# A change to a kernel

A Trainium2 kernel in raw Bass. Each change is traced through the code before it is run; then its result is given, and at the end why.

## The inputs

From the reference program:

~~~python
D_MODEL = 1024
BATCH = 1
SEQ = 512
DEPTH = 2
CHUNK = 64
HEAD_DIM = 64
ATTN_WIDTH = D_MODEL // 2
N_Q_HEADS = ATTN_WIDTH // HEAD_DIM
N_KV_HEADS = 2
GQA_GROUP = N_Q_HEADS // N_KV_HEADS
WINDOW = 128
WINDOW_CHUNKS = WINDOW // CHUNK
POOL_WIDTH = D_MODEL - ATTN_WIDTH
POOL_WINDOWS = (2, 4, 8, 16)
N_POOL_GROUPS = len(POOL_WINDOWS)
POOL_GROUP_WIDTH = POOL_WIDTH // N_POOL_GROUPS
NUM_BUCKETS = 32
MAX_DISTANCE = 128
D_FF = (8 * D_MODEL + 3 * 256 - 1) // (3 * 256) * 256
IN_WIDTH = N_Q_HEADS * HEAD_DIM + 2 * N_KV_HEADS * HEAD_DIM + POOL_WIDTH
EPS = 1e-6
NEG = -1e30
kernel_name = "hybrid_swa_sink_pool_trunk"
_drawn_inputs = setup_inputs
def setup_inputs(seed: int = 0) -> dict:
    key = jax.random.key(seed)
    ks = jax.random.split(key, 14)
    f = jnp.float32
    nrm = lambda k, shape, s: jax.random.normal(k, shape, f) * s
    return {
        "x": nrm(ks[0], (BATCH, SEQ, D_MODEL), 1.0),
        "w_in": nrm(ks[1], (DEPTH, D_MODEL, IN_WIDTH), D_MODEL ** -0.5),
        "w_o": nrm(ks[2], (DEPTH, D_MODEL, D_MODEL), D_MODEL ** -0.5),
        "attn_sink": nrm(ks[3], (DEPTH, N_Q_HEADS), 0.5),
        "rel_bias": nrm(ks[4], (NUM_BUCKETS, N_Q_HEADS), 0.5),
        "pool_w": nrm(ks[5], (DEPTH, N_POOL_GROUPS, POOL_GROUP_WIDTH, POOL_GROUP_WIDTH), POOL_GROUP_WIDTH ** -0.5),
        "pool_scale": 1.0 + nrm(ks[6], (DEPTH, POOL_WIDTH), 0.05),
        "norm_mix": 1.0 + nrm(ks[7], (DEPTH, D_MODEL), 0.05),
        "norm_ffn": 1.0 + nrm(ks[8], (DEPTH, D_MODEL), 0.05),
        "w_gate": nrm(ks[9], (DEPTH, D_MODEL, D_FF), D_MODEL ** -0.5),
        "w_up": nrm(ks[10], (DEPTH, D_MODEL, D_FF), D_MODEL ** -0.5),
        "w_down": nrm(ks[11], (DEPTH, D_FF, D_MODEL), D_FF ** -0.5),
        "norm_final": 1.0 + nrm(ks[12], (D_MODEL,), 0.05),
    }
def setup_inputs(seed=0):
    import zlib
    import numpy as np
    out = dict(_drawn_inputs(seed))
    spreads = {}
    factors = {'attn_sink': 8.0}
    for name, (base, spread) in spreads.items():
        noise = np.random.default_rng([zlib.crc32(name.encode()), seed]).standard_normal(out[name].shape)
        drawn = base * np.exp(spread * noise) if base else spread * noise
        out[name] = __import__('jax').numpy.asarray(drawn.astype(out[name].dtype))
    for name, factor in factors.items():
        out[name] = (out[name] * factor).astype(out[name].dtype)
    return out
~~~

## The kernel

This version passes the check below. Parts that the changes do not touch are left out, as marked.

~~~python
from contextlib import ExitStack
import numpy as np
import concourse.bass as bass
from concourse import mybir
F32 = mybir.dt.float32
F32R = mybir.dt.float32r
ALU = mybir.AluOpType
ACT = mybir.ActivationFunctionType
AX_X = mybir.AxisListType.X
P = 128
S = 512
D = 1024
L = 2
KT = D // P
CH = 64
NC = S // CH
HD = 64
NQ = 8
WIN = 128
NB = 32
POOL_W = (2, 4, 8, 16)
NG = len(POOL_W)
PAD = 16
FF = 2816
FT = FF // P
FH = FT // 2
IN_W = 1280
EPS = 1e-6
NEG = -1e30
REL = CH + WIN - 1
NT = NQ // 2
# ... lines 32 to 34 left out
FREE = 2
def bucket_table():
    rel = np.arange(REL) - (WIN - 1)
    half, exact = NB // 2, NB // 4
# ... lines 39 to 42 left out
    return (np.arange(NB)[:, None] == b[None, :]).astype(np.float32)
def pool_counts():
    t = np.arange(1, PAD + 1, dtype=np.float32)
    return (np.float32(1) / np.minimum(t[None, :], np.array(POOL_W, np.float32)[:, None])).astype(np.float32)
def build(nc, x, w_in, w_o, attn_sink, rel_bias, pool_w, pool_scale, norm_mix, norm_ffn,
          w_gate, w_up, w_down, norm_final, onehot, inv_counts, identity, out):
    ctx = ExitStack()
    with ctx:
        def sb(name, shape, dt=F32):
            return ctx.enter_context(nc.sbuf_tensor(name, shape, dt))
        def sem(name):
            return ctx.enter_context(nc.semaphore(name))
        ctx.enter_context(nc.allow_non_contiguous_dma(reason="small parameters, once"))
        xT = sb("xT", [P, KT, S])
        x_hi = sb("x_hi", [P, KT, S], F32R)
        x_lo = sb("x_lo", [P, KT, S], F32R)
        a_hi = sb("a_hi", [P, FH, S], F32R)
        a_lo = sb("a_lo", [P, FH, S], F32R)
        raw = sb("raw", [P, 2, FH * P])
        w_hi = sb("w_hi", [P, 2, FH * P], F32R)
        w_lo = sb("w_lo", [P, 2, FH * P], F32R)
        square = sb("square", [P, 2, S])
        square_sum = sb("square_sum", [P, S])
# ... lines 66 to 72 stand in the diff
        x_tok = work[:, 0:S // P * D].rearrange("p (t d) -> p t d", d=D)
        gate, sig, silu, act = (work[:, i * S:(i + 1) * S] for i in range(4))
        qT = work[:, 0:NT * S].rearrange("p (c t q) -> p c t q", t=NT, q=CH)
        score = work[:, NT * S:(NT + 2) * S].rearrange("p (c j k) -> p c j k", j=NT, k=WIN)
        prob = work[:, (NT + 2) * S:(NT + 2 + N_PROB) * S].rearrange("p (c j k) -> p c j k", j=NT, k=WIN)
        kT = sb("kT", [P, CH + S])
        vT = sb("vT", [P, CH + S])
        v_band = sb("v_band", [P, NC, P])
        bias = sb("bias", [P, NT, WIN])
        bias_first = sb("bias_first", [P, NT, WIN])
        probT = sb("probT", [P, 2, S])
        neg_max = sb("neg_max", [P, NC, NT])
        row_max = sb("row_max", [P, NC, NT])
        sink_arg = sb("sink_arg", [P, NC, NT])
        sink_exp = sb("sink_exp", [P, NC, NT])
        row_sum = sb("row_sum", [P, NC, NT])
        denom = sb("denom", [P, NC, NT])
        inv_denom = sb("inv_denom", [P, NC, NT])
        pool_in = sb("pool_in", [P, PAD + S])
        win_a = sb("win_a", [P, PAD + S])
# ... lines 93 to 96 left out
        ident = sb("ident", [P, P])
        eps = sb("eps", [P, 1])
        onehot_sb = sb("onehot_sb", [NB, REL])
        rel_sb = sb("rel_sb", [NB, NQ])
        rel_cols = sb("rel_cols", [NB, NQ, CH])
        bias_rows = sb("bias_rows", [P, NT, REL])
        inv_cnt = sb("inv_cnt", [P, NG, PAD])
        N_MIX = L * KT
        N_GAINS = (2 * L + 1) * KT
        N_COLS = N_GAINS + L * NG
        mix_rows = sb("mix_rows", [N_MIX, P])
        param_rows = sb("param_rows", [N_COLS - N_MIX, P])
        param_cols = sb("param_cols", [P, N_COLS])
        gains = param_cols[:, 0:N_GAINS]
        scales = param_cols[:, N_GAINS:N_COLS]
        pool_w_sb = sb("pool_w_sb", [P, L, NG, P])
        sinks = sb("sinks", [P, L, NQ])
        sink_rows = sb("sink_rows", [P, L, NT])
        neg_sink = sb("neg_sink", [P, L, NT])
        pool_wl = sb("pool_wl", [P, NG, P])
        bias_dram = nc.dram_tensor("bias_scratch", (P * NT * REL,), F32)
        def bank(name):
            return ctx.enter_context(nc.psum_tensor(name, [P, S], F32))
        acc = [bank("acc0"), bank("acc1")]
        ps_norm = bank("ps_norm")
        ps_pair = ctx.enter_context(nc.psum_tensor("ps_pair", [P, 2, S], F32))
        ps_score = [ps_pair[:, 0, :], ps_pair[:, 1, :]]
# ... lines 124 to 129 stand in the diff
        ident_loaded = sem("ident_loaded")
        mix_rows_loaded = sem("mix_rows_loaded")
        rows_loaded = sem("rows_loaded")
        bias_params_loaded = sem("bias_params_loaded")
# ... lines 134 to 139 stand in the diff
        bias_rows_psum = sem("bias_rows_psum")
        bias_rows_ready = sem("bias_rows_ready")
        bias_stored = sem("bias_stored")
        bias_loaded = sem("bias_loaded")
        x_turned = sem("x_turned")
        waits_passed = sem("waits_passed")
        loaded = [sem("loaded0"), sem("loaded1")]
        hi_split = sem("hi_split")
        lo_split = sem("lo_split")
        unit_done = sem("unit_done")
        acc_read = sem("acc_read")
        x_updated = sem("x_updated")
        x_hi_ready = sem("x_hi_ready")
        x_split = sem("x_split")
        squared = sem("squared")
        square_added = sem("square_added")
        sum_ready = sem("sum_ready")
        rms_ready = sem("rms_ready")
        rstd_ready = sem("rstd_ready")
# ... lines 159 to 198 left out
        assert sum(IN_DMAS[1::2]) == slot_before_o
        N_PARAMS = 3
        GROUPS = tuple(reversed(range(NG)))
        POOL_U = U_IN - NG
# ... lines 203 to 205 left out
        DIFF_STEP = (4, 6, 7, 8)
# ... lines 207 to 211 left out
        def ds1(i):
            return i if isinstance(i, int) else bass.ds(i, 1)
        def column(t, i):
            return t[:, i:i + 1] if isinstance(i, int) else t[:, bass.ds(i, 1)]
        early_acc = [ps_probT, ps_o]
        def apart(e):
            e.sem_inc(waits_passed, 1)
        def load_x(e, i):
            cols = slice(i * D // 4, (i + 1) * D // 4)
            e.dma_start(x_tok[:, :, cols], x[0].rearrange("(t p) d -> p t d", p=P)[:, :, cols]).then_inc(x_loaded[i], 16)
# ... lines 222 to 226 left out
        def _(sp):
            def load(n, slot, tiles, pairs):
                sp.wait_ge(hi_split, n + 1)
                sp.wait_ge(lo_split, n + 1)
                apart(sp)
                for dst, src in pairs:
                    sp.dma_start(dst, src).then_inc(loaded[slot], 16)
# ... lines 234 to 237 left out
            with sp.Fori(0, L) as l:
                w_l = w_in[bass.ds(l, 1)].rearrange("o (k p) n -> p (o k) n", p=P)
# ... lines 240 to 251 left out
                w_l = w_o[bass.ds(l, 1)]
                with sp.Fori(0, U_O // 2) as i:
                    for s in range(2):
                        v = slot_view(s, KT)
                        cols = bass.ds(i * (2 * P) + s * P, P)
# ... lines 257 to 259 left out
                        pairs += [(v[:, NT:KT, :], w_l[:, NT * P:D, cols].rearrange("o (t p) n -> p (o t) n", p=P))]
                        load(l * UL + i * 2 + (O0 + s), s, KT, pairs)
                for half in range(2):
                    with sp.Fori(0, FH) as f:
                        for s, w in enumerate((w_gate, w_up)):
                            src = w[bass.ds(l, 1), :, bass.ds(f * P + half * FH * P, P)]
                            load(l * UL + f * 2 + (F0[half] + s), s, KT,
                                 [(slot_view(s, KT), src.rearrange("o (k p) n -> p (o k) n", p=P))])
                    with sp.Fori(0, U_DN // 2) as i:
                        for s in range(2):
                            src = w_down[bass.ds(l, 1), half * FH * P:(half + 1) * FH * P,
                                         bass.ds(i * (2 * P) + s * P, P)]
                            load(l * UL + i * 2 + (D0[half] + s), s, FH,
                                 [(slot_view(s, FH), src.rearrange("o (k p) n -> p (o k) n", p=P))])
            for h in range(2):
                for tt in range(S // P):
                    sp.wait_ge(y_tok[tt % 2], h * S // P // 2 + tt // 2 + 1)
                    sp.dma_start(out[0, tt * P:(tt + 1) * P, h * S:(h + 1) * S],
                                 x_tok[:, tt, h * S:(h + 1) * S]).then_inc(out_stored, 16)
# ... lines 279 to 284 stand in the diff
                load_x(a, i)
            for at, src in ((0, norm_ffn.rearrange("l (k p) -> (l k) p", p=P)),
                            (N_MIX, norm_final.rearrange("(k p) -> k p", p=P)),
                            (N_GAINS - N_MIX, pool_scale.rearrange("l (g e) -> (l g) e", e=P))):
# ... lines 289 to 299 stand in the diff
                a.activation(w_hi[:, slot, 0:tiles * P], raw[:, slot, 0:tiles * P], ACT.Copy).then_inc(hi_split, 1)
            def x_post(event, tile, gain_row):
                a.activation(x_hi[:, ds1(tile), :], xT[:, ds1(tile), :], ACT.Copy,
                             scale=column(gains, gain_row * KT + tile)).then_inc(x_hi_ready, 1)
            def x_square(event, tile, slot):
                n = event * KT + tile
                a.wait_ge(square_added, n + 1)
                apart(a)
                a.activation(square[:, slot, :], xT[:, ds1(tile), :], ACT.Square).then_inc(squared, 1)
            def root(event):
                a.wait_ge(sum_ready, event + 1)
                a.activation(rms[:, :], ps_norm[:, :], ACT.Sqrt, scale=1.0 / D, bias=eps[:, 0:1]).then_inc(rms_ready, 1)
            a.wait_ge(const_set, 1)
            a.wait_ge(cols_ready, 1)
            def first_hi(k):
                a.wait_ge(x_updated, k + 1)
# ... lines 316 to 327 stand in the diff
            a.dma_start(bias_dram.ap().rearrange("(p n) -> p n", p=P),
                        bias_rows[:, :, :].rearrange("p j n -> p (j n)")).then_inc(bias_stored, 16)
# ... lines 330 to 341 stand in the diff
                def next_in(u):
                    split_hi(n0 + u, u % 2, KT, lc + sum(IN_DMAS[u % 2:u + 1:2]))
# ... lines 344 to 349 stand in the diff
                    n = l * NC + c
                    a.wait_ge(neg_max_ready, n + 1)
                    if c >= N_PROB:
                        a.wait_ge(probs_turned, n + 1 - N_PROB)
                    for j in range(NT):
                        a.activation(prob[:, c % N_PROB, j, :], score[:, c % 2, j, :], ACT.Exp,
                                     bias=neg_max[:, c, j:j + 1], accum_out=row_sum[:, c, j:j + 1])
                    a.wait_ge(sink_arg_ready, n + 1)
                    a.activation(sink_exp[:, c, :], sink_arg[:, c, :], ACT.Exp).then_inc(probs_ready, 1)
                def probs_out(c):
                    n = l * NC + c
                    a.wait_ge(probs_turned, n + 1)
                    if c >= 2:
                        a.wait_ge(heads_done, n - 1)
                    a.activation(probT[:, c % 2, :], ps_probT[:, :], ACT.Copy).then_inc(probT_ready, 1)
                def heads_out(c):
                    n = l * NC + c
                    a.wait_ge(heads_done, n + 1)
                    a.activation(a_hi[:, 0:NT, c * CH:(c + 1) * CH],
                                 ps_o[:, 0:NT * CH].rearrange("p (t q) -> p t q", t=NT), ACT.Copy).then_inc(heads_hi, 1)
                def pool_out(i):
                    a.wait_ge(pool_mapped, l * NG + i + 1)
                    apart(a)
                    a.activation(a_hi[:, NT + GROUPS[i], :], ps_pool[:, :], ACT.Copy,
                                 scale=column(scales, l * NG + GROUPS[i])).then_inc(pool_hi, 1)
# ... lines 375 to 389 left out
                def o_pair(i, last):
                    for s in range(2):
                        if last:
# ... lines 393 to 395 left out
                        a.wait_ge(acc_read, n0 + i * 2 + (O0 + s + 1 + FREE))
# ... lines 397 to 404 left out
                def glu_pair(half, f, split_next, last=False):
                    before = slot_before_ffn + half * U_FFN // 2
                    at = n0 + f * 2 + (F0[half] + 2)
                    def split(s):
                        split_hi(at + s, s, FH if last else KT, lc + f + (before + 2))
                    if split_next:
                        split(0)
                    a.wait_ge(acc_read, at + (FREE - 1))
                    a.activation(sig, gate, ACT.Sigmoid).then_inc(sig_ready, 1)
                    if split_next and not last:
                        split(1)
                    a.wait_ge(acc_read, at + FREE)
                    a.activation(a_hi[:, ds1(f), :], act, ACT.Copy).then_inc(act_hi, 1)
                    if split_next and last:
                        split(1)
                def down_pair(half, i, last):
                    before = slot_before_ffn + half * U_FFN // 2 + FH
                    for s in range(2):
                        if not last:
# ... lines 424 to 428 left out
                        if half == 1:
                            a.wait_ge(acc_read, n0 + i * 2 + (D0[half] + s + 1 + FREE))
                            x_post(l * 2 + 2, i * 2 + s, l + 1)
                            x_square(l * 2 + 2, i * 2 + s, s)
                def down(half):
                    with a.Fori(0, U_DN // 2 - 1) as i:
                        down_pair(half, i, False)
                    down_pair(half, U_DN // 2 - 1, True)
                for half in range(2):
                    if half == 0:
                        glu_pair(0, 0, False)
                    with a.Fori(1 - half, FH - 1) as f:
                        glu_pair(half, f, True)
                    glu_pair(half, FH - 1, True, last=True)
                    if half == 0:
                        down(0)
                with a.If(l < L - 1):
                    down(1)
            n0 = (L - 1) * UL
            for u in range(U_DN):
# ... lines 449 to 455 stand in the diff
            a.activation(rms_tok[:, :], ps_norm[:, 0:S // P], ACT.Sqrt, scale=1.0 / D, bias=eps[:, 0:1]).then_inc(token_rms, 1)
            a.wait_ge(token_rstd, 1)
            for h in range(2):
                for tt in range(1, S // P, 2):
                    a.wait_ge(y_turned, h * S // P + tt + 1)
                    a.activation(x_tok[:, tt, h * S:(h + 1) * S], y_banks[h][tt], ACT.Copy,
                                 scale=rstd_tok[:, tt:tt + 1]).then_inc(y_tok[1], 1)
# ... lines 463 to 478 stand in the diff
                                w_hi[:, slot, 0:tiles * P].bitcast(F32), ALU.subtract).then_inc(lo_split, 1)
            def add_square(event, tile, slot):
                n = event * KT + tile
                p.wait_ge(squared, n + 1)
                p.wait_ge(square_added, n + FREE)
                p.tensor_tensor(square_sum[:, :], square_sum[:, :], square[:, slot, :], ALU.add).then_inc(square_added, 1)
            def add_first_squares(event):
                if not isinstance(event, int) or event:
                    p.wait_ge(sum_ready, event)
# ... lines 488 to 495 stand in the diff
            for k in range(2, KT):
                add_square(0, k, k % 2)
            with p.Fori(0, L) as l:
                n0 = l * UL
                for u in range(2, POOL_U + 2):
                    split_lo(n0 + u, u % 2, KT)
                ws = l * WINDOW_STEPS
                def window(i, e):
                    if e == 1:
                        p.wait_ge(pairs_summed, l * NG + i + 1)
                    else:
                        p.wait_ge(window_step, ws + sum(GROUPS[:i]) + e - 1)
                    src, dst = (win_a, win_b)[(e - 1) % 2], (win_a, win_b)[e % 2]
                    p.tensor_tensor(dst[:, PAD:PAD + S], src[:, PAD:PAD + S], src[:, PAD - (1 << e):PAD + S - (1 << e)],
                                    ALU.add).then_inc(window_step, 1)
                def scale_probs(c):
                    n = l * NC + c
                    p.wait_ge(inv_denom_ready, n + 1)
                    p.tensor_tensor(prob[:, c % N_PROB, :, :], prob[:, c % N_PROB, :, :],
                                    inv_denom[:, c, :].unsqueeze(2).to_broadcast([P, NT, WIN]), ALU.mult).then_inc(probs_scaled, 1)
# ... lines 516 to 522 left out
                split_lo(n0 + POOL_U + 2 + NG - 1, 1, KT)
# ... lines 524 to 535 left out
                def glu_pair(half, f, last):
                    for s in range(2):
                        split_lo(n0 + f * 2 + (F0[half] + 2 + s), s, FH if last else KT)
                def down_pair(half, i, last):
                    for s in range(2):
                        split_lo(n0 + i * 2 + (D0[half] + 2 + s), s, KT if last else FH)
                        if half == 1:
                            if last:
# ... lines 544 to 548 left out
                    with p.Fori(1, U_DN // 2 - 1) as i:
                        down_pair(half, i, False)
                    down_pair(half, U_DN // 2 - 1, True)
                for half in range(2):
                    with p.Fori(0, FH - 1) as f:
                        glu_pair(half, f, False)
                    glu_pair(half, FH - 1, True)
                    if half == 0:
                        down(0)
                with p.If(l < L - 1):
                    down(1)
            for u in range(U_DN - 1):
                if u + FREE < U_DN:
                    split_lo((L - 1) * UL + D0[1] + 2 + u, u % 2, FH)
                if u == 1:
                    add_first_squares(2 * L)
                elif u > 1:
                    add_square(2 * L, u, u % 2)
        @block.tensor
        def _(pe):
# ... lines 569 to 592 stand in the diff
            def unit(n, slot, tiles, hi, lo, ready=None, order=None, part=None, bank=None, read_to=None):
                order = order or list(range(tiles))
                lo_k, hi_k = part or (0, tiles)
                bank = acc[slot] if bank is None else bank
                if lo_k == 0:
                    unit_waits(n, read_to)
                for at in range(lo_k, hi_k):
                    k = order[at]
                    if ready:
                        ready(k)
                    cols = slice(k * P, (k + 1) * P)
                    terms = ((w_hi, hi), (w_hi, lo), (w_lo, hi))
                    for m, (w, r) in enumerate(terms):
                        mm = pe.matmul(bank[:, :], w[:, slot, cols], r[:, k, :],
                                       start=(at == 0 and m == 0), stop=(at == tiles - 1 and m == 2))
                if hi_k == tiles:
                    mm.then_inc(unit_done, 1)
            def first_pairs(n, event, sum_in):
                x_ready = lambda k: pe.wait_ge(x_split, event * KT + k + 1)
                for i in range(4):
                    for part in ((0, KT // 2), (KT // 2, KT)):
                        unit(n + i, i % 2, KT, x_hi, x_lo, part=part, ready=None if i else x_ready,
                             bank=early_acc[i] if i < 2 else None, read_to=n + i - 4 if i >= 2 else None)
                        if i == sum_in and part[0] == 0:
# ... lines 617 to 622 stand in the diff
                    def ready(k):
                        pe.wait_ge(act_split, l * (2 * FH) + half * FH + k + 1)
                    for s in range(2):
                        unit(l * UL + i * 2 + (D0[half] + s), s, FH, a_hi, a_lo, ready=ready if first and s == 0 else None)
                down_pair(0, True)
                with pe.Fori(1, U_DN // 2) as i:
                    down_pair(i, False)
            with pe.Fori(0, L) as l:
# ... lines 631 to 637 stand in the diff
                mm.then_inc(v_turned, 1)
                for u in range(4, POOL_U):
                    unit(n0 + u, u % 2, KT, x_hi, x_lo)
                def scores(c):
                    n = l * NC + c
                    if c == 0:
                        pe.wait_ge(acc_read, n0 + (U_IN - NG + FREE))
                        pe.wait_ge(v_band_ready, l + 1)
                    else:
                        pe.wait_ge(scores_biased, n)
                    for j in range(NT):
                        g, t = j // 2, 2 * (j % 2)
                        part = slice(g * HD, (g + 1) * HD)
                        mm = pe.matmul(ps_score[g][:, (j % 2) * WIN:(j % 2 + 1) * WIN], qT[part, c, t:t + 2, :].rearrange("d t q -> d (t q)"),
                                       kT[part, c * CH:c * CH + WIN], start=True, stop=True)
                    mm.then_inc(scores_done, 1)
                def turn_probs(c):
                    n = l * NC + c
                    pe.wait_ge(probs_scaled, n + 1)
                    if c:
                        pe.wait_ge(probT_ready, n)
                    for j in range(NT):
                        mm = pe.transpose(ps_probT[:, j * P:(j + 1) * P], prob[:, c % N_PROB, j, :], ident[:, :])
                    mm.then_inc(probs_turned, 1)
                def values(c):
# ... lines 663 to 666 left out
                    for g in range(2):
                        mm = pe.matmul(ps_o[g * HD:(g + 1) * HD, 0:2 * P], v_band[:, c, g * HD:(g + 1) * HD],
                                       probT[:, c % 2, g * 2 * P:(g + 1) * 2 * P], start=True, stop=True)
                    mm.then_inc(heads_done, 1)
                def map_pool(i):
                    n = l * NG + i
# ... lines 673 to 677 left out
                    pe.matmul(ps_pool[:, :], pool_wl[:, GROUPS[i], :], pool_d[:, :], start=True, stop=True).then_inc(pool_mapped, 1)
                def pool_ready(k):
                    if k >= NT:
                        pe.wait_ge(pool_split, l * NG + GROUPS.index(k - NT) + 1)
# ... lines 682 to 709 left out
                for s in range(2):
                    if s == 1:
                        o_part(1, (3, 4))
                    for t in range(NT):
                        for w in (w_hi, w_lo):
                            pe.matmul(acc[s][:, :], w[:, s, t * P:(t + 1) * P], a_hi[:, t, :], start=False, stop=False)
                    if s == 0:
                        pe.wait_ge(heads_split, l * NC + NC)
                    for t in range(NT):
                        mm = pe.matmul(acc[s][:, :], w_hi[:, s, t * P:(t + 1) * P], a_lo[:, t, :], start=False, stop=(t == NT - 1))
                    mm.then_inc(unit_done, 1)
# ... lines 721 to 735 left out
                with pe.If(l < L - 1):
                    down(l, 1)
            down(L - 1, 1)
            def turn_y(h, tt):
                for k in range(KT // 2):
                    mm = pe.transpose(y_banks[h][tt][:, k * P:(k + 1) * P],
                                      xT[:, h * KT // 2 + k, tt * P:(tt + 1) * P], ident[:, :])
                mm.then_inc(y_turned, 1)
            pe.wait_ge(y_ready, KT // 2)
            for tt in range(S // P):
                turn_y(0, tt)
            pe.wait_ge(square_added, 2 * L * KT + KT - 1 + FREE)
            pe.wait_ge(squared, 2 * L * KT + KT)
            for t in range(S // P):
                pe.matmul(ps_norm[:, t:t + 1], square_sum[:, t * P:(t + 1) * P], ones[:, 0:1], start=True, stop=False)
                mm = pe.matmul(ps_norm[:, t:t + 1], square[:, 1, t * P:(t + 1) * P], ones[:, 0:1], start=False, stop=True)
            mm.then_inc(token_sums, 1)
            pe.wait_ge(y_ready, KT)
            for tt in range(S // P):
                if tt == S // P - 1:
                    pe.wait_ge(y_tok[0], 1)
                turn_y(1, tt)
        @block.vector
        def _(v):
            v.sem_inc(acc_read, FREE)
            def x_lo_part(event, tile, gain_row):
                v.wait_ge(x_hi_ready, event * KT + tile + 1)
# ... lines 763 to 782 stand in the diff
            for h in range(2):
                part = slice(h * CH, (h + 1) * CH)
                v.tensor_copy(sink_rows[part, :, :], s2[part, :, :, h]).then_inc(setup_dve, 1)
            v.wait_ge(setup_dve, 2)
            v.tensor_scalar(neg_sink[:, :, :], sink_rows[:, :, :], -1.0, None, ALU.mult).then_inc(setup_dve, 1)
            def invert_rms(event):
                v.wait_ge(rms_ready, event + 1)
                v.reciprocal(rstd[:, :], rms[:, :]).then_inc(rstd_ready, 1)
                v.wait_ge(rstd_ready, event + 1)
                apart(v)
            def x_add(n, slot, tile):
                v.wait_ge(unit_done, n + 1 + FREE)
                v.tensor_tensor(xT[:, ds1(tile), :], acc[slot][:, :], xT[:, ds1(tile), :], ALU.add).then_inc(acc_read, 1)
            def times_rstd(n, bank, dst, chunks=False):
                v.wait_ge(unit_done, n + 1 + FREE)
                src, r = bank[:, :], rstd[:, :]
                if chunks:
                    src, r = (t.rearrange("p (c q) -> p c q", q=CH) for t in (src, r))
                v.tensor_tensor(dst, src, r, ALU.mult).then_inc(acc_read, 1)
            with v.Fori(0, L) as l:
                n0 = l * UL
                e0 = l * 2
                v.tensor_copy(pool_wl[:, :, :], pool_w_sb[:, bass.ds(l, 1), :, :].rearrange("p o g e -> p (o g) e")).then_inc(pool_wl_ready, 1)
                invert_rms(e0)
                times_rstd(n0, early_acc[0], kT[:, CH:CH + S])
                times_rstd(n0 + 1, early_acc[1], vT[:, CH:CH + S])
                for t in range(NT):
                    times_rstd(n0 + 2 + t, acc[t % 2], qT[:, :, t, :], chunks=True)
                    if t == 1:
                        v.wait_ge(v_turned, l + 1)
                        for h in range(2):
                            last = v.tensor_copy(v_band[:, h * NT:(h + 1) * NT, :].rearrange("p c d -> p (c d)"), ps_score[h])
                        last.then_inc(v_band_ready, 1)
                def biased(c):
# ... lines 817 to 820 left out
                    v.scalar_tensor_tensor(score[:, c % 2, :, :].rearrange("p (g t) k -> p g (t k)", g=2), ps_pair[:, :, 0:2 * WIN],
                                           HD ** -0.5, (bias_first if c == 0 else bias)[:, :, :].rearrange("p (g t) k -> p g (t k)", g=2),
# ... lines 823 to 826 left out
                    v.scalar_tensor_tensor(neg_max[:, c, :], row_max[:, c, :], -1.0,
                                           neg_sink[:, bass.ds(l, 1), :].rearrange("p o j -> p (o j)"),
                                           ALU.mult, ALU.min).then_inc(neg_max_ready, 1)
                    v.wait_ge(neg_max_ready, n + 1)
                    v.tensor_tensor(sink_arg[:, c, :], sink_rows[:, bass.ds(l, 1), :].rearrange("p o j -> p (o j)"),
# ... lines 832 to 838 left out
                def heads_lo(c):
                    v.wait_ge(heads_hi, l * NC + c + 1)
                    cols = slice(c * CH, (c + 1) * CH)
                    v.tensor_tensor(a_lo[:, 0:NT, cols], ps_o[:, 0:NT * CH].rearrange("p (t q) -> p t q", t=NT),
                                    a_hi[:, 0:NT, cols].bitcast(F32), ALU.subtract).then_inc(heads_split, 1)
                def pool_in_and_pairs(i):
                    if i:
                        v.wait_ge(pool_d_ready, l * NG + i)
                    times_rstd(n0 + POOL_U + i, acc[i % 2], pool_in[:, PAD:PAD + S])
                    v.wait_ge(acc_read, n0 + (POOL_U + i + 1 + FREE))
                    v.tensor_tensor(win_a[:, PAD:PAD + S], pool_in[:, PAD:PAD + S], pool_in[:, PAD - 1:PAD + S - 1],
                                    ALU.add).then_inc(pairs_summed, 1)
                def pool_diff(i):
                    g = GROUPS[i]
                    n = l * NG + i
                    total = (win_a, win_b)[g % 2]
                    if g:
                        v.wait_ge(window_step, l * WINDOW_STEPS + sum(GROUPS[:i + 1]))
                    else:
                        v.wait_ge(pairs_summed, n + 1)
                    if i:
                        v.wait_ge(pool_mapped, n)
                    v.scalar_tensor_tensor(pool_d[:, PAD:S], total[:, 2 * PAD:PAD + S], 1.0 / POOL_W[g],
                                           pool_in[:, 2 * PAD:PAD + S], ALU.mult, ALU.subtract)
                    v.tensor_tensor(head_mean[:, :], total[:, PAD:2 * PAD], inv_cnt[:, g, :], ALU.mult).then_inc(head_mean_ready, 1)
                    v.wait_ge(head_mean_ready, n + 1)
                    v.tensor_tensor(pool_d[:, 0:PAD], head_mean[:, :], pool_in[:, PAD:2 * PAD], ALU.subtract).then_inc(pool_d_ready, 1)
                def pool_lo(i):
                    g = GROUPS[i]
                    v.wait_ge(pool_hi, l * NG + i + 1)
                    v.scalar_tensor_tensor(a_lo[:, NT + g, :], ps_pool[:, :], column(scales, l * NG + g),
                                           a_hi[:, NT + g, :].bitcast(F32), ALU.mult, ALU.subtract).then_inc(pool_split, 1)
                v.wait_ge(bias_loaded, 64)
                v.wait_ge(const_set, 1)
                for c in range(STEPS):
                    if c >= 4:
                        heads_lo(c - 4)
                    if c < NC:
# ... lines 877 to 882 stand in the diff
                        if c == DIFF_STEP[i] and i < NG - 1:
# ... lines 884 to 891 stand in the diff
                        x_lo_part(e0 + 1, i * 2 + s, ffn_gain(l))
                with v.Fori(0, U_O // 2) as i:
                    o_pair(i)
                invert_rms(e0 + 1)
                def glu_pair(half, f, banks):
                    n = l * (2 * FH) + f + half * FH
                    times_rstd(n0 + f * 2 + F0[half], banks[0], gate)
                    v.wait_ge(sig_ready, n + 1)
                    v.tensor_tensor(silu, gate, sig, ALU.mult).then_inc(silu_ready, 1)
                    v.wait_ge(silu_ready, n * 2 + 1)
                    v.tensor_tensor(silu, silu, rstd[:, :], ALU.mult).then_inc(silu_ready, 1)
                    v.wait_ge(silu_ready, n * 2 + 2)
                    v.wait_ge(unit_done, n0 + f * 2 + (F0[half] + 2 + FREE))
                    v.tensor_tensor(act, banks[1][:, :], silu, ALU.mult).then_inc(acc_read, 1)
                    v.wait_ge(act_hi, n + 1)
                    v.tensor_tensor(a_lo[:, ds1(f), :], act, a_hi[:, ds1(f), :].bitcast(F32),
                                    ALU.subtract).then_inc(act_split, 1)
                def down(half):
                    with v.Fori(0, U_DN // 2) as i:
# ... lines 911 to 914 left out
                for half in range(2):
                    if half == 0:
                        glu_pair(0, 0, early_acc)
                    with v.Fori(1 - half, FH) as f:
                        glu_pair(half, f, acc)
                    if half == 0:
                        down(0)
                with v.If(l < L - 1):
                    down(1)
            for u in range(U_DN):
# ... lines 925 to 927 left out
                v.tensor_scalar(xT[:, u, :], xT[:, u, :], column(gains, 2 * L * KT + u), None, ALU.mult).then_inc(y_ready, 1)
# ... lines 929 to 931 left out
            for h in range(2):
                for tt in range(0, S // P, 2):
                    v.wait_ge(y_turned, h * S // P + tt + 1)
                    v.tensor_scalar(x_tok[:, tt, h * S:(h + 1) * S], y_banks[h][tt], rstd_tok[:, tt:tt + 1], None,
                                    ALU.mult).then_inc(y_tok[0], 1)
_INS = ["x", "w_in", "w_o", "attn_sink", "rel_bias", "pool_w", "pool_scale", "norm_mix", "norm_ffn",
        "w_gate", "w_up", "w_down", "norm_final"]
def kernel(**inputs):
# ... lines 940 to 943 left out
    data |= {"onehot": bucket_table(), "inv_counts": pool_counts(), "identity": np.eye(P, dtype=np.float32)}
# ... lines 945 to 950 left out
~~~

## The check

Each version is built for the chip and then run in the instruction-level simulator with its race detector on. The run must end, and the outputs must be finite and agree with the reference within bounds. A version can fail by a data race, a semaphore race, a deadlock, NaN or inf, wrong values, a read of memory that it has not written, or a refusal by the build. The simulator fills memory that was never written with NaN and refuses most reads of bytes that still belong to an earlier tile.

## Change 1, to the kernel above

~~~diff
--- before.py
+++ after.py
@@ -66,7 +66,7 @@
         rms = sb("rms", [P, S])
         rstd = sb("rstd", [P, S])
         rms_tok = sb("rms_tok", [P, S // P])
-        root_warm = sb("root_warm", [P, 1])
+        table_warm = sb("table_warm", [P, 2])
         rstd_tok = sb("rstd_tok", [P, S // P])
         N_PROB = 3
         work = sb("work", [P, (NT + 2 + N_PROB) * S])
@@ -124,6 +124,11 @@
         ps_probT = bank("ps_probT")
         ps_o = bank("ps_o")
         ps_pool = bank("ps_pool")
+        x_banks = [acc[0][:, :], acc[1][:, :], ps_score[0], ps_score[1]]
+        bias_banks = [ps_norm, ps_pool]
+        BIAS_COLS = 224
+        params_psum = ps_pool[:, 2 * BIAS_COLS:2 * BIAS_COLS + N_COLS]
+        assert REL <= BIAS_COLS
         y_banks = [[ps_score[0], ps_score[1], ps_probT[:, :], ps_o[:, :]],
                    [ps_pool[:, :], acc[0][:, :], acc[1][:, :], ps_score[0]]]
         x_loaded = [sem(f"x_loaded{i}") for i in range(4)]
@@ -134,6 +139,7 @@
         params_loaded = sem("params_loaded")
         cols_turned = sem("cols_turned")
         cols_ready = sem("cols_ready")
+        eps_set = sem("eps_set")
         const_set = sem("const_set")
         setup_dve = sem("setup_dve")
         bias_cols_ready = sem("bias_cols_ready")
@@ -279,6 +285,7 @@
             sp.wait_ge(out_stored, 16 * 2 * (S // P))
         @block.scalar
         def _(a):
+            a.sem_inc(hi_split, FREE)
             a.dma_start(mix_rows[:, :], norm_mix.rearrange("l (k p) -> (l k) p", p=P)).then_inc(mix_rows_loaded, 16)
             a.dma_start(ident[:, :], identity).then_inc(ident_loaded, 16)
             for i in range(2, 4):
@@ -289,11 +296,8 @@
                 a.dma_start(param_rows[at:at + src.shape[0], :], src).then_inc(rows_loaded, 16)
             a.dma_start(onehot_sb[:, :], onehot).then_inc(bias_params_loaded, 16)
             a.dma_start(rel_sb[:, :], rel_bias).then_inc(bias_params_loaded, 16)
-            for dst, src in ((inv_cnt[:, :, :], inv_counts.partition_broadcast(P)),
-                             (sinks[:, :, :], attn_sink.partition_broadcast(P)),
-                             (pool_w_sb[:, :, :, :], pool_w.rearrange("l g c e -> c l g e"))):
-                a.dma_start(dst, src).then_inc(params_loaded, 16)
-            a.sem_inc(hi_split, FREE)
+            a.wait_ge(eps_set, 1)
+            a.activation(table_warm[:, 0:1], eps[:, :], ACT.Copy)
             def split_hi(n, slot, tiles, load_count):
                 a.wait_ge(loaded[slot], load_count * 16)
                 a.wait_ge(unit_done, n + 1)
@@ -316,12 +320,19 @@
                 x_post(0, k, 0)
             for k in range(KT):
                 first_hi(k)
-                if k == 1:
+                if k == 2:
                     split_hi(0, 0, KT, 1)
                 if 2 <= k < 6:
                     x_square(0, k - 2, k % 2)
                 if k == 3:
+                    a.wait_ge(bias_params_loaded, 32)
+                    a.activation(rel_cols[:, :, :], rel_sb[:, :].unsqueeze(2).to_broadcast([NB, NQ, CH]),
+                                 ACT.Copy).then_inc(bias_cols_ready, 1)
                     split_hi(1, 1, KT, 1)
+                    for dst, src in ((inv_cnt[:, :, :], inv_counts.partition_broadcast(P)),
+                                     (sinks[:, :, :], attn_sink.partition_broadcast(P)),
+                                     (pool_w_sb[:, :, :, :], pool_w.rearrange("l g c e -> c l g e"))):
+                        a.dma_start(dst, src).then_inc(params_loaded, 16)
             x_square(0, 4, 0)
             x_square(0, 5, 1)
             a.wait_ge(bias_rows_ready, 1)
@@ -330,12 +341,6 @@
             x_square(0, 6, 0)
             x_square(0, 7, 1)
             a.wait_ge(cols_ready, 2)
-            a.wait_ge(bias_stored, 16)
-            row = NT * REL
-            for dst, key in ((bias, 0), (bias_first, CH)):
-                for h in range(2):
-                    shifted = bass.AP(bias_dram, h * CH * row + CH - 1 + key, [[row - 1, CH], [REL, NT], [1, WIN - key]])
-                    a.dma_start(dst[h * CH:(h + 1) * CH, :, key:WIN], shifted).then_inc(bias_loaded, 16)
             with a.Fori(0, L) as l:
                 n0 = l * UL
                 lc = l * slot_layer
@@ -344,6 +349,13 @@
                 next_in(2)
                 next_in(3)
                 root(l * 2)
+                with a.If(l < 1):
+                    a.wait_ge(bias_stored, 16)
+                    row = NT * REL
+                    for dst, key in ((bias, 0), (bias_first, CH)):
+                        for h in range(2):
+                            shifted = bass.AP(bias_dram, h * CH * row + CH - 1 + key, [[row - 1, CH], [REL, NT], [1, WIN - key]])
+                            a.dma_start(dst[h * CH:(h + 1) * CH, :, key:WIN], shifted).then_inc(bias_loaded, 16)
                 for u in range(4, POOL_U + 2):
                     next_in(u)
                 def exps(c):
@@ -449,7 +461,7 @@
                 if u + FREE < U_DN:
                     split_hi(n0 + D0[1] + 2 + u, u % 2, FH, L * slot_layer - U_DN // 2 + u // 2 + 2)
                 elif u == U_DN - 1:
-                    a.activation(root_warm[:, :], eps[:, :], ACT.Sqrt)
+                    a.activation(table_warm[:, 1:2], eps[:, :], ACT.Sqrt)
                 a.wait_ge(acc_read, n0 + D0[1] + u + 1 + FREE)
                 x_square(2 * L, u, u % 2)
             a.wait_ge(token_sums, 1)
@@ -463,16 +475,16 @@
         @block.gpsimd
         def _(g_):
             p = g_
+            p.sem_inc(lo_split, FREE)
+            p.sem_inc(square_added, FREE)
+            p.memset(eps[:, :], EPS).then_inc(eps_set, 1)
             p.memset(ones[:, :], 1.0)
-            p.memset(eps[:, :], EPS)
             p.memset(kT[:, 0:CH], 0.0)
             p.memset(vT[:, 0:CH], 0.0)
             p.memset(pool_in[:, 0:PAD], 0.0)
             p.memset(win_a[:, 0:PAD], 0.0)
             p.memset(win_b[:, 0:PAD], 0.0)
             p.memset(bias_first[:, :, 0:CH], NEG).then_inc(const_set, 1)
-            p.sem_inc(lo_split, FREE)
-            p.sem_inc(square_added, FREE)
             def split_lo(n, slot, tiles):
                 p.wait_ge(hi_split, n + 1 + FREE)
                 p.tensor_tensor(w_lo[:, slot, 0:tiles * P], raw[:, slot, 0:tiles * P],
@@ -488,8 +500,6 @@
                     apart(p)
                 p.wait_ge(squared, event * KT + 2)
                 p.tensor_tensor(square_sum[:, :], square[:, 0, :], square[:, 1, :], ALU.add).then_inc(square_added, 2)
-            p.wait_ge(bias_params_loaded, 32)
-            p.tensor_copy(rel_cols[:, :, :], rel_sb[:, :].unsqueeze(2).to_broadcast([NB, NQ, CH])).then_inc(bias_cols_ready, 1)
             split_lo(0, 0, KT)
             add_first_squares(0)
             split_lo(1, 1, KT)
@@ -569,24 +579,23 @@
             pe.sem_inc(unit_done, FREE)
             pe.wait_ge(ident_loaded, 16)
             pe.wait_ge(mix_rows_loaded, 16)
-            pe.transpose(ps_pool[:, 0:N_MIX], mix_rows[:, :], ident[0:N_MIX, 0:N_MIX]).then_inc(cols_turned, 1)
+            pe.transpose(params_psum[:, 0:N_MIX], mix_rows[:, :], ident[0:N_MIX, 0:N_MIX]).then_inc(cols_turned, 1)
             for k in range(KT):
                 if k % 2 == 0:
                     pe.wait_ge(x_loaded[k // 2], 16)
-                if k >= 2:
-                    pe.wait_ge(x_updated, k - 1)
+                if k >= 4:
+                    pe.wait_ge(x_updated, k - 3)
                 for tt in range(S // P):
-                    mm = pe.transpose(acc[k % 2][:, tt * P:(tt + 1) * P], x_tok[:, tt, k * P:(k + 1) * P], ident[:, :])
+                    mm = pe.transpose(x_banks[k % 4][:, tt * P:(tt + 1) * P], x_tok[:, tt, k * P:(k + 1) * P], ident[:, :])
                 mm.then_inc(x_turned, 1)
-                if k == 5:
-                    pe.wait_ge(bias_cols_ready, 1)
-                    for j in range(NT):
-                        mm = pe.matmul(ps_score[j // 2][:, (j % 2) * 256:(j % 2) * 256 + REL],
-                                       rel_cols[:, 2 * j:2 * j + 2, :].rearrange("b h q -> b (h q)"), onehot_sb[:, :],
-                                       start=True, stop=True)
-                    mm.then_inc(bias_rows_psum, 1)
             pe.wait_ge(rows_loaded, 16 * 3)
-            pe.transpose(ps_pool[:, N_MIX:N_COLS], param_rows[:, :], ident[0:N_COLS - N_MIX, 0:N_COLS - N_MIX]).then_inc(cols_turned, 1)
+            pe.transpose(params_psum[:, N_MIX:N_COLS], param_rows[:, :], ident[0:N_COLS - N_MIX, 0:N_COLS - N_MIX]).then_inc(cols_turned, 1)
+            pe.wait_ge(bias_cols_ready, 1)
+            for j in range(NT):
+                mm = pe.matmul(bias_banks[j // 2][:, (j % 2) * BIAS_COLS:(j % 2) * BIAS_COLS + REL],
+                               rel_cols[:, 2 * j:2 * j + 2, :].rearrange("b h q -> b (h q)"), onehot_sb[:, :],
+                               start=True, stop=True)
+            mm.then_inc(bias_rows_psum, 1)
             def unit_waits(n, read_to=None):
                 pe.wait_ge(lo_split, n + 1 + FREE)
                 pe.wait_ge(acc_read, n + 1 if read_to is None else read_to + 1 + FREE)
@@ -617,6 +626,7 @@
                             sum_squares(event)
             def sum_squares(event):
                 pe.wait_ge(square_added, event * KT + KT + FREE)
+                pe.wait_ge(bias_rows_ready, 1)
                 pe.matmul(ps_norm[:, :], ones[:, :], square_sum[:, :], start=True, stop=True).then_inc(sum_ready, 1)
             def down(l, half):
                 def down_pair(i, first):
@@ -631,7 +641,6 @@
                 n0 = l * UL
                 e0 = l * 2
                 first_pairs(n0, e0, 2)
-                pe.wait_ge(bias_rows_ready, 1)
                 pe.wait_ge(acc_read, n0 + (2 + FREE))
                 for c in range(NC):
                     mm = pe.transpose(ps_score[c // 4][:, (c % 4) * P:(c % 4 + 1) * P], vT[:, c * CH:c * CH + WIN], ident[:, :])
@@ -763,20 +772,20 @@
                 v.scalar_tensor_tensor(x_lo[:, ds1(tile), :], xT[:, ds1(tile), :], column(gains, gain_row * KT + tile),
                                        x_hi[:, ds1(tile), :].bitcast(F32), ALU.mult, ALU.subtract).then_inc(x_split, 1)
             v.wait_ge(cols_turned, 1)
-            v.tensor_copy(param_cols[:, 0:N_MIX], ps_pool[:, 0:N_MIX]).then_inc(cols_ready, 1)
+            v.tensor_copy(param_cols[:, 0:N_MIX], params_psum[:, 0:N_MIX]).then_inc(cols_ready, 1)
             v.wait_ge(cols_ready, 1)
             for k in range(KT + 1):
                 if k < KT:
                     v.wait_ge(x_turned, k + 1)
-                    v.tensor_copy(xT[:, k, :], acc[k % 2][:, :]).then_inc(x_updated, 1)
+                    v.tensor_copy(xT[:, k, :], x_banks[k % 4]).then_inc(x_updated, 1)
                 if k:
                     x_lo_part(0, k - 1, 0)
             v.wait_ge(bias_rows_psum, 1)
             for j in range(NT):
-                last = v.tensor_copy(bias_rows[:, j, :], ps_score[j // 2][:, (j % 2) * 256:(j % 2) * 256 + REL])
+                last = v.tensor_copy(bias_rows[:, j, :], bias_banks[j // 2][:, (j % 2) * BIAS_COLS:(j % 2) * BIAS_COLS + REL])
             last.then_inc(bias_rows_ready, 1)
             v.wait_ge(cols_turned, 2)
-            v.tensor_copy(param_cols[:, N_MIX:N_COLS], ps_pool[:, N_MIX:N_COLS]).then_inc(cols_ready, 1)
+            v.tensor_copy(param_cols[:, N_MIX:N_COLS], params_psum[:, N_MIX:N_COLS]).then_inc(cols_ready, 1)
             v.wait_ge(cols_ready, 2)
             v.wait_ge(params_loaded, 16 * N_PARAMS)
             s2 = sinks[:, :, :].rearrange("p l (j h) -> p l j h", h=2)
@@ -877,6 +886,8 @@
                         biased(c)
                     if 1 <= c <= NC:
                         normaliser(c - 1)
+                    if c == DIFF_STEP[NG - 1]:
+                        pool_diff(NG - 1)
                     if c in MAP_STEP:
                         pool_lo(MAP_STEP.index(c))
                     for i in range(NG):
@@ -884,8 +895,6 @@
                             pool_diff(i)
                         if c == PAIRS_STEP[i]:
                             pool_in_and_pairs(i)
-                    if c == DIFF_STEP[NG - 1]:
-                        pool_diff(NG - 1)
                 def o_pair(i):
                     for s in range(2):
                         x_add(n0 + i * 2 + (O0 + s), s, i * 2 + s)
~~~

### Trace

1. Hunks in order.
 - `root_warm` becomes `table_warm` [P, 2], 4 more bytes per partition.
 - New names `x_banks`, `bias_banks`, `params_psum`; new semaphore `eps_set`.
 - ACT: `sem_inc(hi_split, FREE)` goes first, the parameter DMAs move to k == 3, and a warm-up Copy of `eps` is added.
 - ACT: the first `split_hi` moves to k == 2, and `rel_cols` is now filled by ACT.
 - ACT: the four bias loads move into `a.If(l < 1)`.
 - Pool: `sem_inc`s go first, `eps` is set first, and the `rel_cols` copy is removed.
 - PE: x transposes rotate over four banks, parameter transposes go to `params_psum`, and bias matmuls go to `ps_norm` and `ps_pool`; the `bias_rows_ready` wait moves.
 - DVE: matching reads, and `pool_diff(NG - 1)` moves forward within its step.

2. Bank extents. Bias rows take columns 0 to 190 and 224 to 414, since REL = 64 + 128 - 1 = 191. N_COLS = 5*8 + 2*4 = 48, so `params_psum` is columns 448 to 495 of `ps_pool`. No overlap, and both end before 512. The matmul of j = 1 starts with `start=True` in the bank holding j = 0. The Trainium skill (PSUM) says such a start clears written-bits of the bank, not data, and nothing accumulates onto the bias rows afterwards. Extents are sound.

3. x transposes. k = 0..3 write acc0, acc1, score0, score1 unguarded, each for the first time. k = 4 has `pe.wait_ge(x_updated, k - 3)`, value 1, which is the copy of k = 0 out of acc0. k = 5 waits 2, k = 6 waits 3 (score0), k = 7 waits 4 (score1). DVE reads `x_banks[k % 4]` after `x_turned` k + 1. Writer and reader agree for every k.

4. Does anything write these four banks before the last copies? Units 0 and 1 write `early_acc` (`ps_probT`, `ps_o`). Unit 0 calls `x_ready(k)` up to `x_split` 8, which `x_lo_part(0, 7, 0)` on DVE raises after all eight copies. Unit 2 into acc0 comes later on PE. `read_to` = -2 gives it only `acc_read` >= 1, so the protection is unit 0's earlier wait on the same queue. The transposes of `vT` into the score banks wait `acc_read` n0 + 4, later still. No early overwrite.

5. Can PE write `ps_pool` while DVE reads it? The first parameter copy precedes xT copy 0 on DVE, with `v.wait_ge(cols_ready, 1)` between. PE's second transpose follows its wait for `x_updated` 4. DVE then waits `bias_rows_psum`, so the bias reads start after the last matmul. Its `cols_turned` 2 read comes afterwards, with PE's next writes in other banks. `map_pool` depends on `pool_d_ready`, raised by DVE much later. Same-bank overlap is excluded.

6. `ps_norm` holds bias rows of j = 0, 1. Its next writer is `sum_squares`, which now has `pe.wait_ge(bias_rows_ready, 1)`. The increment sits on the j = 3 copy, after the earlier copies in DVE order. ACT's `root` reads `ps_norm` only after `sum_ready`. The removed wait before the `vT` transposes protected `ps_score`, which no longer holds bias rows, and step 4 orders its x data. The moved wait covers the new bank.

7. `rel_cols` on ACT. `a.wait_ge(bias_params_loaded, 32)` precedes it, both DMAs having been issued earlier by ACT. PE waits `bias_cols_ready` 1, which also implies `onehot_sb` has arrived. A [32, 8, 64] fp32 Copy from a broadcast SBUF read is an ordinary ScalarE operation. Writer, count and operand agree.

8. Can startup lock up?
 - ACT at k = 2: x_post 2, `split_hi(0)`, square 0. At k = 3: square 1, `rel_cols`, `split_hi(1)`.
 - `square_added` starts at 2, so squares 0 and 1 pass waits of 1 and 2.
 - At k = 4, square 2 needs 3. Pool does `split_lo(0)` on `hi_split` 3, then the first add on `squared` 2, raising it to 4. Pool's `split_lo(1)` follows on `hi_split` 4.
 - Squares 4 and 5 need 5 and 6, given by `add_square` of tiles 2 and 3, which need only squares 2 and 3.
 - PE's bias matmuls need `rel_cols`, done at k = 3, and DVE's bias copies need only those and earlier x parts. ACT's wait for `bias_rows_ready` therefore ends.
 
 No cycle appears among the startup waits.

9. Parameter DMAs at k == 3 write `inv_cnt`, `sinks`, `pool_w_sb`. DVE still waits 48 on `params_loaded` before reading `sinks`, and its later `pool_wl` copy and `inv_cnt` reads follow. ACT does not wait for DVE's parameter step until `cols_ready` 2, by when all three are issued. Counts hold.

10. Bias loads under `a.If(l < 1)`. For l = 0 they run once: `bias_stored` 16, then four DMAs, giving `bias_loaded` 64. For l = 1 none run, and DVE's wait of 64 is already met. `root(0)` precedes them and needs `sum_ready`. PE gives that after `bias_rows_ready`, without `bias_loaded`. DVE's projections before its `bias_loaded` wait do not need the tables. `bias_first[:, :, 0:CH]` is Pool's and disjoint from these loads, with `const_set` waited. It is not a circular dependency.

11. `eps`: Pool's memset carries `eps_set`; ACT waits 1, then reads [P, 1] into `table_warm[:, 0:1]`. The later Sqrt writes the other column. No consumer reads either. The three `sem_inc`s move ahead on their own engines, before any increment of the same semaphores there. First waits then count from FREE as before.

12. `pool_diff(3)` at c = 8 now precedes the step's `pool_lo` and `pool_in_and_pairs`. GROUPS[3] = 0, so it waits `pairs_summed` l*4 + 4 and `pool_mapped` l*4 + 3. The first is raised by `pool_in_and_pairs(3)` on DVE itself. Were `PAIRS_STEP[3]` 8, DVE would wait on its own later instruction. `pool_in_and_pairs(3)` needs diff 2, at step 7, beside its PE unit, and within step 7 the loop reaches i = 3 after diff 2, so DVE's order lets step 7 hold it. `PAIRS_STEP` and `MAP_STEP` are in left-out lines. Likewise `pool_mapped` 3 could need `pool_lo(1)` if that stood at step 8. Printed lines leave this open, without showing a cycle.

13. Data in that move: `pool_d` is overwritten after `pool_mapped` 3, when map 2 has read it; `win_a` and `pool_in` are guarded by `pairs_summed`; `head_mean` by its own semaphore. The move changes no operand.

14. Weighing. Every rebanked PSUM access has a matching wait. The riskiest new access, PE's `ps_norm` sum over the bias rows, is closed by `pe.wait_ge(bias_rows_ready, 1)` in `sum_squares`. The remaining doubt is the step order of `pool_diff(3)`, whose failure would be a deadlock. The forecast is a pass.

Verdict before the run: it passes the check (chance of passing: 80 in 100).

### Result

The version passed the check.

## Why change 1 passed

A near version failed with a data race:

~~~text
PsumBankConflict: PSUM bank conflict (core 0): DVE READ(ps_pool) and the earlier PE WRITE(ps_pool) both use PSUM bank 7, partitions 0-31, and nothing orders them: the earlier instruction is PE instruction #38 and engine DVE is only synchronized with PE instructions through #37.
Prior Instruction I-1682 :  PE Matmult wait:S[rows_loaded]>=48 out=[dt.float32@ps_pool_set+464:[[512, 128], [1, 32]]] in=[dt.float32@ident_set:[[128, 32], [1, 32]], dt.float32@param_rows_set:[[128, 32], [1, 128]]] start_tensor_calc=True stop_tensor_calc=True is_transpose=True tile_size=(32, 128) tile_position=(0, 0)  update:S[cols_turned]++1
[cut]
~~~

From that version to this one:

~~~diff
--- before.py
+++ after.py
@@ -589,4 +589,6 @@
                     mm = pe.transpose(x_banks[k % 4][:, tt * P:(tt + 1) * P], x_tok[:, tt, k * P:(k + 1) * P], ident[:, :])
                 mm.then_inc(x_turned, 1)
+            pe.wait_ge(rows_loaded, 16 * 3)
+            pe.transpose(params_psum[:, N_MIX:N_COLS], param_rows[:, :], ident[0:N_COLS - N_MIX, 0:N_COLS - N_MIX]).then_inc(cols_turned, 1)
             pe.wait_ge(bias_cols_ready, 1)
             for j in range(NT):
@@ -595,6 +597,4 @@
                                start=True, stop=True)
             mm.then_inc(bias_rows_psum, 1)
-            pe.wait_ge(rows_loaded, 16 * 3)
-            pe.transpose(params_psum[:, N_MIX:N_COLS], param_rows[:, :], ident[0:N_COLS - N_MIX, 0:N_COLS - N_MIX]).then_inc(cols_turned, 1)
             def unit_waits(n, read_to=None):
                 pe.wait_ge(lo_split, n + 1 + FREE)
~~~

The tight place is `ps_pool`, which now holds both `params_psum` (columns 448 to 495) and the bias rows of j = 2 and 3 (columns 0 to 190 and 224 to 414). Disjoint columns do not help: the message applies the conflict rule to bank 7, partitions 0-31, and the Trainium skill (PSUM) says a TensorE write and a VectorE read in one bank and quadrant collide whatever the address.

In the passing version the `param_rows` transpose stands before the bias matmuls, and `mm.then_inc(bias_rows_psum, 1)` hangs on the last of them. The skill (TensorE) says matmuls complete in program order, so `v.wait_ge(bias_rows_psum, 1)` also covers that transpose, and no PE write to `ps_pool` follows until `map_pool`, which needs DVE's own later work.

The near version issued the transpose after that increment. DVE, released by `bias_rows_psum`, read bias columns while the write at `ps_pool_set+464` (448 + N_MIX of 16) was unordered; its `cols_turned` wait comes only after the copies. Counting 1 + 32 transposes and 4 matmuls gives 37, so #37 is likely the last bias matmul and #38 the transpose. The DVE instruction is not printed; it is likely the j = 2 copy, the first after that wait to read that bank.

On a chip. No chip run of this version is shown, and a pass in the simulator leaves that open.

The trace in hindsight. The forecast was right. Step 5 decided it: "the bias reads start after the last matmul", with PE's next writes in other banks. It leaves unsaid that the transpose precedes those matmuls on PE, which is the order the near version lacked. Step 14 named `ps_norm` as the riskiest access; the near run broke in `ps_pool`. Step 12 rested on left-out `PAIRS_STEP` and `MAP_STEP`; the pass settles that the moved `pool_diff(NG - 1)` makes no deadlock.

To carry over. When two results of different kinds are packed into one PSUM bank, check for each reader that every PE write to that bank in the reader's quadrants is either issued no later than a matmul, transpose or explicit drain whose completion the reader's engine has already learned by a wait or a draining barrier, directly or through another engine, or waits until that read is done, even if the columns are disjoint.
